# A change to a kernel

A Trainium2 kernel in raw Bass. Each change is traced through the code before it is run; then its result is given, and at the end why.

## The inputs

From the reference program:

~~~python
D_MODEL = 1024
BATCH = 1
SEQ = 256
DEPTH = 1
D_MIX = D_MODEL
ATTN_WIDTH = D_MIX // 2
HGRN_WIDTH = D_MIX - ATTN_WIDTH
ATTN_HEAD_DIM = 64
N_Q_HEADS = ATTN_WIDTH // ATTN_HEAD_DIM
N_KV_HEADS = 2
KV_WIDTH = N_KV_HEADS * ATTN_HEAD_DIM
WINDOW = 128
ATTN_BLOCK = 128
HGRN_HEAD_DIM = 128
N_HGRN_HEADS = HGRN_WIDTH // HGRN_HEAD_DIM
HGRN_CHUNK = 64
N_EXPERTS = 32
TOP_K = 4
D_EXPERT = D_MODEL
SWIGLU_LIMIT = 7.0
SWIGLU_ALPHA = 1.702
LN_EPS = 1e-5
RMS_EPS = 1e-6
DEEPNORM_ALPHA = (2.0 * DEPTH) ** 0.25
DEEPNORM_BETA = (8.0 * DEPTH) ** -0.25
IN_WIDTHS = (ATTN_WIDTH, KV_WIDTH, KV_WIDTH, HGRN_WIDTH, HGRN_WIDTH, HGRN_WIDTH, HGRN_WIDTH, HGRN_WIDTH)
IN_COLS = sum(IN_WIDTHS)
IN_SPLITS = tuple(int(c) for c in np.cumsum(IN_WIDTHS)[:-1])
kernel_name = 'hymba_swa_hgrn2_moe_encoder'
_drawn_inputs = setup_inputs
def setup_inputs(seed: int = 0) -> dict:
    key = jax.random.key(seed)
    ks = jax.random.split(key, 20)
    f32 = jnp.float32
    nrm = lambda k, shape, sc: jax.random.normal(k, shape, f32) * sc
    col_scale = jnp.concatenate([
        jnp.full((w,), sc, f32) for w, sc in zip(
            IN_WIDTHS, (1.0, 1.0, DEEPNORM_BETA, 1.0, DEEPNORM_BETA, 1.0, 1.0, 1.0))])
    return {
        'x': nrm(ks[0], (BATCH, SEQ, D_MODEL), 1.0),
        'emb_ln_g': 1.0 + nrm(ks[1], (D_MODEL,), 0.02),
        'emb_ln_b': nrm(ks[2], (D_MODEL,), 0.02),
        'w_in': nrm(ks[3], (DEPTH, D_MODEL, IN_COLS), D_MODEL ** -0.5) * col_scale,
        'attn_sink': nrm(ks[4], (DEPTH, N_Q_HEADS), 0.5),
        'hgrn_lb_logits': nrm(ks[5], (2, DEPTH + 1, HGRN_WIDTH), 0.1),
        'hgrn_norm_g': 1.0 + nrm(ks[6], (DEPTH, HGRN_WIDTH), 0.02),
        'w_out': nrm(ks[7], (DEPTH, D_MIX, D_MODEL), D_MIX ** -0.5 * DEEPNORM_BETA),
        'ln1_g': 1.0 + nrm(ks[8], (DEPTH, D_MODEL), 0.02),
        'ln1_b': nrm(ks[9], (DEPTH, D_MODEL), 0.02),
        'w_router': nrm(ks[10], (DEPTH, D_MODEL, N_EXPERTS), D_MODEL ** -0.5),
        'b_router': nrm(ks[11], (DEPTH, N_EXPERTS), 0.01),
        'w_up': nrm(ks[12], (DEPTH, N_EXPERTS, D_MODEL, 2 * D_EXPERT), D_MODEL ** -0.5),
        'b_up': nrm(ks[13], (DEPTH, N_EXPERTS, 2 * D_EXPERT), 0.01),
        'w_down': nrm(ks[14], (DEPTH, N_EXPERTS, D_EXPERT, D_MODEL), D_EXPERT ** -0.5 * DEEPNORM_BETA),
        'b_down': nrm(ks[15], (DEPTH, N_EXPERTS, D_MODEL), 0.01),
        'ln2_g': 1.0 + nrm(ks[16], (DEPTH, D_MODEL), 0.02),
        'ln2_b': nrm(ks[17], (DEPTH, D_MODEL), 0.02),
    }
def setup_inputs(seed=0):
    import zlib
    import numpy as np
    out = dict(_drawn_inputs(seed))
    spreads = {}
    factors = {'attn_sink': 4.59,
     'hgrn_norm_g': 4.64,
     'b_router': 2.935,
     'b_up': 8.0,
     'b_down': 8.0,
     'ln2_g': 2.864,
     'ln2_b': 2.874}
    for name, (base, spread) in spreads.items():
        noise = np.random.default_rng([zlib.crc32(name.encode()), seed]).standard_normal(out[name].shape)
        drawn = base * np.exp(spread * noise) if base else spread * noise
        out[name] = __import__('jax').numpy.asarray(drawn.astype(out[name].dtype))
    for name, factor in factors.items():
        out[name] = (out[name] * factor).astype(out[name].dtype)
    return out
~~~

## The kernel

This version passes the check below. Parts that the changes do not touch are left out, as marked.

~~~python
from contextlib import ExitStack
# ... lines 2 to 8 stand in the diff
ACT = mybir.ActivationFunctionType
AX_X = mybir.AxisListType.X
P = 128
TOPK = 4
WINDOW = 128
HG_CHUNK = 64
# ... lines 15 to 19 left out
SLOTS = 64
def counted(eng, sem):
    state = {"n": 0}
    def tick(ins):
        state["n"] += 1
        ins.then_inc(sem, 1)
    def settle():
        eng.wait_ge(sem, state["n"])
    def link(ins):
        tick(ins)
        settle()
    return link, tick, settle, state
def encoder_layer(nc, x, emb_ln_g, emb_ln_b, w_in, attn_sink, hgrn_lb_logits, hgrn_norm_g, w_out,
                  ln1_g, ln1_b, w_router, b_router, w_up, b_up, w_down, b_down, ln2_g, ln2_b, out):
    D = x.shape[2]
    KT = D // P
    TT = x.shape[1] // P
    TOK = TT * P
    NE = w_router.shape[2]
    FF = w_down.shape[2]
# ... lines 40 to 45 left out
    NPASS = NE + TOK * TOPK // (SLOTS + 1) + 1
    NPASS += NPASS % 2
    UPC, DNC = KT, KT // 2
    CHUNKS = UPC + DNC
    CW = 2 * FF
    A0, K0, Q0 = 0, HQ * DH, HQ * DH + 2 * NG * DH
    GROUPS = [("qa", A0, HQ * DH), ("kv", K0, 2 * NG * DH), ("zf0", Q0 + 2 * HW, HW), ("zf1", Q0 + 3 * HW, HW),
              ("qh", Q0, HW), ("ih", Q0 + HW, HW), ("zg", Q0 + 4 * HW, HW)]
# ... lines 54 to 72 stand in the diff
            return half[:, i, :]
        hg = [dict(k=wide(8 + d * 8), C=wide(9 + d * 8), A=wide(10 + d * 8), Dl=wide(11 + d * 8),
# ... lines 75 to 78 left out
        state = ring[:, 2, :].rearrange("p (d i n) -> p d i n", d=2, i=2)
        state3 = ring[:, 3, 0:1024].rearrange("p (d n) -> p d n", d=2)
# ... lines 81 to 90 stand in the diff
        route = hT[:, :, :].rearrange("p k n -> p (k n)")
        hot = route[:, 0:2 * TT * TOPK * NE].rearrange("p (m t j e) -> p m t j e", m=2, t=TT, j=TOPK)
        pick = route[:, 512:512 + TT * SLOTS].rearrange("p (t n) -> p t n", t=TT)
        gpick = route[:, 640:640 + TT * 2 * SLOTS].rearrange("p (t n) -> p t n", t=TT)
# ... lines 95 to 106 stand in the diff
        cat = catm[:, :].rearrange("p (t n) -> p t n", t=TT)
        mixa = sb("mixa", [P, 4 * NH * TOK])
# ... lines 109 to 113 left out
        SIDE = CHUNKS - len(side)
        va = sb("va", [P, TT, P])
        ident = sb("ident", [P, P])
# ... lines 117 to 130 left out
        embT = sb("embT", [P, 2, KT])
# ... lines 132 to 155 left out
        esel = sb("esel", [P, NPASS])
# ... lines 157 to 166 stand in the diff
                 "kpT_ready aT_ready S_ready chunk_used picked put_ps gath_done xg_ready xT_ps actT_ps "
                 "scat_done scat_read put_ready xT_ready actT_ready y_ready glu_ready sig_ready act_ready "
                 "acc_ready stored dve_step act_step pool_step tail_step").split()
        s = {n: sem(n) for n in names}
        win_in = [sem(f"win_in{i}") for i in range(WBUF)]
        proj_read = [sem(f"proj_read{i}") for i in range(len(GROUPS))]
        job_read = [sem(f"job_read{i}") for i in range(4)]
        chunk_in = [sem(f"chunk_in{i}") for i in range(CHUNKS)]
# ... lines 175 to 193 left out
        def job_is_done(eng, j):
            eng.wait_ge(s["job_done"], J[j] + 1)
        def job_is_read(eng, j):
            eng.wait_ge(job_read[J[j] % 4], J[j] // 4 + 1)
        def job_bank(j):
            return bank[J[j] % 4]
        def read(ins, j):
            ins.then_inc(job_read[J[j] % 4], 1)
# ... lines 202 to 205 left out
        def a_of(d):
# ... lines 207 to 218 stand in the diff
            return proj_bank(name, c)[:, :].rearrange("p (h n) -> p h n", h=2)
        def chunk_of(d, i):
            return i if d == 0 else NC - 1 - i
# ... lines 222 to 228 stand in the diff
        def load_chunk(sp, e, c, aside=False):
            dst = side[c - SIDE] if aside else ring[:, c, :]
# ... lines 231 to 245 stand in the diff
                    for i, v in enumerate((emb_ln_g, emb_ln_b)):
                        sp.dma_start(lnp[:, i, :], v.partition_broadcast(P)).then_inc(s["emb_in"], 16)
# ... lines 248 to 255 stand in the diff
            sp.dma_start(lnp[:, 0, :], ln1_g[0].partition_broadcast(P)).then_inc(s["ln1_in"], 16)
            sp.dma_start(lnp[:, 1, :], ln1_b[0].partition_broadcast(P)).then_inc(s["ln1_in"], 16)
# ... lines 258 to 264 left out
            sp.wait_ge(s["job_done"], J["o", 1, 0] + 1)
# ... lines 266 to 269 left out
            load_chunk(sp, 0, 3)
# ... lines 271 to 279 stand in the diff
            sp.wait_ge(s["x1_ready"], 2 * TT)
            sp.dma_start(lnp[:, 0, :], ln2_g[0].partition_broadcast(P)).then_inc(s["ln2_in"], 16)
            sp.dma_start(lnp[:, 1, :], ln2_b[0].partition_broadcast(P)).then_inc(s["ln2_in"], 16)
            def replaces(p, c):
                sp.wait_ge(s["chunk_used"], p * CHUNKS + c + 1)
# ... lines 285 to 300 left out
            npass = sp.value_load(plan[0:1, NPASS:NPASS + 1], min_val=NE, max_val=NPASS - 1)
# ... lines 302 to 313 left out
        def _(pool):
            link, _, _, _ = counted(pool, s["pool_step"])
            const, _, _, _ = counted(pool, s["consts"])
# ... lines 317 to 342 left out
            const(g.iota(part[:, :], pattern=[[0, 1]], base=0, channel_multiplier=1,
# ... lines 344 to 356 stand in the diff
        def _(act):
            a = nc.scalar
            link, tick, settle, _ = counted(act, s["act_step"])
            act.dma_start(rows[0:16, :], hgrn_lb_logits.rearrange("d i (h p) -> (d i h) p", p=P)).then_inc(s["rows_in"], 16)
            act.dma_start(rows[16:24, :], emb_ln_g.rearrange("(k p) -> k p", p=P)).then_inc(s["rows_in"], 16)
            act.dma_start(rows[24:32, :], emb_ln_b.rearrange("(k p) -> k p", p=P)).then_inc(s["rows_in"], 16)
# ... lines 363 to 367 left out
            def turned(kind, t, i):
                job_is_done(act, (kind, t, i))
                read(a.copy(hT[:, 4 * i:4 * i + 4, t * P:(t + 1) * P],
                            job_bank((kind, t, i))[:, :].rearrange("p (k n) -> p k n", k=4)), (kind, t, i))
            act.wait_ge(s["consts"], EPS_CONSTS)
# ... lines 373 to 392 stand in the diff
            act.dma_start(wr[:, :, :], w_router[0].rearrange("(k p) n -> p k n", p=P)).then_inc(s["par_in"], 16)
            act.dma_start(br[:, :], b_router[0].partition_broadcast(P)).then_inc(s["par_in"], 16)
# ... lines 395 to 401 left out
            def log_gate(d):
                act.wait_ge(s["logf_ready"], d + 1)
                a.activation(hg[d]["C"], hg[d]["qe"], ACT.Ln).then_inc(s["logf_in"], 1)
            def exps(d):
                act.wait_ge(s["exps_in"], 2 * d + 1)
                a.activation(hg[d]["qrel"], hg[d]["A"], ACT.Exp).then_inc(s["k_ready"], 1)
                a.activation(hg[d]["krel"], hg[d]["A"], ACT.Exp, scale=-1.0).then_inc(s["k_ready"], 1)
                act.wait_ge(s["exps_in"], 2 * d + 2)
# ... lines 410 to 425 left out
            def k_turned(d):
                job_is_done(act, ("kpT", d, TT - 1))
                for t in range(TT):
                    read(a.copy(kpt(d)[:, t, :], job_bank(("kpT", d, t))[:, :]), ("kpT", d, t))
# ... lines 430 to 447 stand in the diff
            log_gate(1)
            exps(0)
# ... lines 450 to 460 stand in the diff
            sig_out(1)
# ... lines 462 to 491 left out
            def tokens_in(p):
                act.wait_ge(s["gath_done"], p + 1)
                a.copy(xg, bank[0][:, :]).then_inc(s["xg_ready"], 1)
# ... lines 495 to 497 left out
            def expert_pass(p, last=False):
# ... lines 499 to 505 left out
                a.copy(putT[:, :], bank[2][:, 0:TOK]).then_inc(s["put_ready"], 1)
                act.wait_ge(s["actT_ps"], p + 1)
                a.copy(actT, bank[3][:, :]).then_inc(s["actT_ready"], 1)
# ... lines 509 to 522 stand in the diff
                expert_pass(p)
            expert_pass(last_pass, last=True)
# ... lines 525 to 527 left out
        def _(dve):
            v = nc.vector
            link, tick, settle, vstate = counted(dve, s["dve_step"])
# ... lines 531 to 539 left out
            for t in range(TT):
# ... lines 541 to 544 left out
                v.tensor_scalar(X[:, t, :], X[:, t, :], mv[:, t, 0:1], rstd[:, t:t + 1], ALU.subtract,
                                ALU.mult).then_inc(s["h_ready"], 1)
            dve.wait_ge(s["lb_ps"], 1)
            v.tensor_copy(embT[:, :, :], bank[7][:, 16:32].rearrange("p (m k) -> p m k", m=2)).then_inc(s["hT_params"], 1)
            tick(v.tensor_copy(lbt[:, :, :, :], bank[7][:, 0:16].rearrange("p (d i h) -> p d i h", d=2, i=2)))
            dve.wait_ge(s["hT_params"], 1)
# ... lines 551 to 576 stand in the diff
            link(v.tensor_tensor(lbs[:, :, :], lbe[:, :, 0, :], lbe[:, :, 1, :], ALU.add))
# ... lines 578 to 581 left out
            dve.wait_ge(s["emb_in"], 32)
# ... lines 583 to 591 left out
            dve.sem_inc(proj_read[GI["kv"]], 1)
            def cseq(ap):
                return ap.rearrange("p (c n) -> p c n", n=HG_CHUNK)
            def gates(d):
# ... lines 596 to 601 left out
                v.tensor_scalar(B["k"], B["qe"], -1.0, 1.0, ALU.mult, ALU.add).then_inc(s["logf_ready"], 1)
            def rescaled(d):
                B = hg[d]
                dve.wait_ge(s["logf_in"], d + 1)
                way = slice(None, None, -1) if d else slice(None)
                link(v.tensor_tensor_scan(B["C"][:, way], scanm, B["C"][:, way], 0.0, ALU.mult, ALU.add))
                last, ref = (HG_CHUNK - 1, HG_CHUNK // 2) if d == 0 else (0, HG_CHUNK - 1 - HG_CHUNK // 2)
                C3 = cseq(B["C"])
                shape = [P, NH * NC, HG_CHUNK]
                v.tensor_tensor(cseq(B["A"]), C3, C3[:, :, ref:ref + 1].broadcast_to(shape),
                                ALU.subtract).then_inc(s["exps_in"], 1)
# ... lines 613 to 619 stand in the diff
                settle()
                dve.sem_inc(proj_read[GI["qh"]], 1)
            def scaled(d):
                B = hg[d]
                dve.wait_ge(s["k_ready"], 4 * d + 4)
                last = HG_CHUNK - 1 if d == 0 else 0
                tick(v.tensor_copy(decay[:, d, :], cseq(B["qe"])[:, :, last]))
                v.tensor_tensor(B["kp"], B["kp"], B["k"], ALU.mult).then_inc(s["kpT_ready"], 1)
                v.tensor_tensor(B["qrel"], B["qrel"], qhT, ALU.mult).then_inc(s["aT_ready"], 1)
                v.tensor_tensor(B["krel"], B["krel"], B["k"], ALU.mult).then_inc(s["aT_ready"], 1)
                tick(v.memset(a_of(d), 0.0))
                settle()
                v.tensor_tensor(B["qe"], B["qe"], qhT, ALU.mult).then_inc(s["S_ready"], 1)
# ... lines 633 to 656 left out
            def mixed(b):
# ... lines 658 to 668 left out
                dve.sem_inc(job_read[J["pv", b, 0] % 4], 1)
# ... lines 670 to 676 left out
            def states(d, i):
# ... lines 678 to 681 left out
                else:
                    job_is_read(dve, ("kv", d, i - 1))
                    for h in range(NH):
                        w = slice(h * P, (h + 1) * P)
                        ins = v.scalar_tensor_tensor(out=S(d, i)[:, w], in0=S(d, i - 1)[:, w],
                                                     scalar=decay[:, d, h * NC + c:h * NC + c + 1], in1=ps[:, w],
                                                     op0=ALU.mult, op1=ALU.add)
                        if h < NH - 1:
# ... lines 690 to 704 stand in the diff
            q_in()
# ... lines 706 to 712 left out
            mixed(2)
# ... lines 714 to 719 stand in the diff
                dve.wait_ge(s["zg_sig"], t + 1)
                link(v.tensor_tensor(gz[:, t, :], gz[:, t, :], proj_bank("zg", t)[:, :], ALU.mult))
                link(v.tensor_tensor(gz[:, t, :], gz[:, t, :], normg[:, :], ALU.mult))
            dve.sem_inc(proj_read[GI["zg"]], 1)
# ... lines 724 to 726 left out
            for t in range(TT):
# ... lines 728 to 735 left out
                dve.sem_inc(s["rec_cat"], 1)
                dve.sem_inc(job_read[J["o", t, 0] % 4], 1)
# ... lines 738 to 747 left out
            for t in range(TT):
# ... lines 749 to 757 left out
                for n in range(2):
# ... lines 759 to 765 left out
                    v.scalar_tensor_tensor(out=X[:, t, w], in0=X[:, t, w], scalar=rstd[:, t:t + 1],
                                           in1=lnp[:, 1, w], op0=ALU.mult, op1=ALU.add).then_inc(s["x1_ready"], 1)
# ... lines 768 to 770 left out
            dve.sem_inc(s["top_ready"], 1)
# ... lines 772 to 776 left out
            v.tensor_reduce(mask[:, :, :], hot[:, 0, :, :, :].rearrange("p t j e -> p t e j"), AX_X,
                            ALU.add).then_inc(s["mask_ready"], 1)
            dve.wait_ge(s["mask_ready"], 1)
            dve.wait_ge(s["rank_done"], 1)
            link(v.scalar_tensor_tensor(out=key[:, :, :], in0=bank[6][:, 0:TT * NE].rearrange("p (t e) -> p t e", t=TT),
                                        scalar=NOT_HERE, in1=mask[:, :, :], op0=ALU.add, op1=ALU.mult))
            v.tensor_scalar(key[:, :, :], key[:, :, :], -NOT_HERE, None, ALU.add).then_inc(s["key_ready"], 1)
# ... lines 784 to 790 stand in the diff
            for t in range(TT):
# ... lines 792 to 794 left out
            v.tensor_reduce(gate[:, :, :], hot[:, 1, :, :, :].rearrange("p t j e -> p t e j"), AX_X,
                            ALU.add).then_inc(s["gate_ready"], 1)
            link(v.tensor_copy(cnt[:, 0:1], bank[7][0:NE, 0:1]))
            for i in range(1, TOK // SLOTS):
                tick(v.tensor_scalar(cnt[:, i:i + 1], cnt[:, 0:1], float(SLOTS * i + 1), None, ALU.is_ge))
            settle()
# ... lines 801 to 807 stand in the diff
            link(v.scalar_tensor_tensor(out=dlt[:, 2, :], in0=dlt[:, 0, :], scalar=cnt[:, 4:5], in1=dlt[:, 1, :],
# ... lines 809 to 816 stand in the diff
                tick(v.tensor_scalar(acc[:, t, :], X[:, t, :], DEEP_ALPHA, None, ALU.mult))
            dve.wait_ge(s["plan_ps"], 1)
            v.tensor_copy(plan[0:1, 0:NPASS], bank[4][0:1, 0:NPASS]).then_inc(s["plan_ready"], 1)
            v.tensor_scalar(plan[0:1, NPASS:NPASS + 1], bank[4][0:1, NPASS:NPASS + 1], float(NE), None,
                            ALU.add).then_inc(s["plan_ready"], 1)
            v.tensor_scalar(plan[0:1, NPASS + 1:NPASS + 2], bank[4][0:1, NPASS:NPASS + 1], float(NE - 1), None,
                            ALU.add).then_inc(s["plan_ready"], 1)
# ... lines 824 to 826 left out
            dve.sem_inc(s["scat_read"], 1)
            done = vstate["n"]
            def scattered(p, q):
                dve.wait_ge(s["scat_done"], 4 * p + q + 1)
                w = slice((q % 2) * 512, (q % 2) * 512 + 512)
                v.tensor_tensor(acc[:, q // 2, w], acc[:, q // 2, w], bank[4 + q][:, :], ALU.add).then_inc(s["scat_read"], 1)
            def expert_pass(p, here, following, last=False):
                dve.wait_ge(s["put_ps"], p + 1)
                for t in range(TT):
                    v.tensor_scalar(gpick[:, t, :], iota_s[:, :, :].rearrange("p a n -> p (a n)"),
                                    keyp[:, t, here], gatep[:, t, here],
                                    ALU.is_equal, ALU.mult).then_inc(s["picked"], 1)
                dve.wait_ge(s["gath_done"], p + 1)
                dve.wait_ge(s["chunk_used"], p * CHUNKS + 2)
                for t in range(0 if last else TT):
                    v.tensor_scalar(pick[:, t, :], iota_s[:, 0, :], keyp[:, t, following], None,
                                    ALU.is_equal).then_inc(s["picked"], 1)
                if not last:
                    v.tensor_copy(bsel[:, :], esel[:, following].broadcast_to([P, SLOTS])).then_inc(s["picked"], 1)
                for n in range(2):
                    dve.wait_ge(s["chunk_used"], p * CHUNKS + UPC)
# ... lines 848 to 851 left out
                for n in range(2):
# ... lines 853 to 855 left out
                    v.scalar_tensor_tensor(out=lin[:, w], in0=lin[:, w], scalar=1.0, in1=glu[:, w],
                                           op0=ALU.add, op1=ALU.mult).then_inc(s["dve_step"], 1)
                    dve.wait_ge(s["dve_step"], done + 4 * p + 3 + n)
# ... lines 859 to 866 stand in the diff
                    scattered(p, q)
            dve.wait_ge(s["plan_ready"], 3)
            npass = dve.value_load(plan[0:1, NPASS:NPASS + 1], min_val=NE, max_val=NPASS - 1)
# ... lines 870 to 874 left out
            _, t3, s3, _ = counted(dve, s["tail_step"])
            dve.wait_ge(s["ln2_in"], 32)
            for t in range(TT):
                for n in range(2):
                    dve.wait_ge(s["scat_done"], 4 * npass + 2 * t + n + 1)
# ... lines 880 to 882 left out
            for t in range(TT):
# ... lines 884 to 891 left out
                for n in range(2):
                    w = slice(n * 512, n * 512 + 512)
                    v.scalar_tensor_tensor(out=acc[:, t, w], in0=acc[:, t, w], scalar=rstd[:, t:t + 1],
                                           in1=lnp[:, 1, w], op0=ALU.mult, op1=ALU.add).then_inc(s["acc_ready"], 1)
        @block.tensor
        def _(pe):
            mm = nc.tensor.matmul
            tr = nc.tensor.transpose
            pe.wait_ge(s["consts"], IDENT_CONSTS)
# ... lines 901 to 908 left out
            def project(name, half):
                u, g = UI[name, half], GI[name]
                if half == 0 and g == 1:
# ... lines 912 to 931 stand in the diff
                if name in ("zf0", "zf1", "qh", "qa"):
                    ins = products([(proj_bank(name, c)[:, side_by], tiles[c], slice(0, TOK)) for c in range(2)])
# ... lines 934 to 937 left out
                else:
                    ins = products([(proj_bank(name, t)[:, side_by], slice(0, 256), tiles[t]) for t in range(TT)],
                                   columns=False)
                ins.then_inc(s["proj_done"], 1)
            def mix_out(t, part_, n):
                if part_ == 0 and n == 0:
                    pe.wait_ge(proj_read[GI["zg" if t == 0 else "ih"]], 1)
                    pe.wait_ge(s["wout_in"], 32)
# ... lines 946 to 997 left out
            for step in STEPS:
# ... lines 999 to 1048 left out
                elif kind == "pT":
                    pe.wait_ge(s["prob_ready"], d + 1)
                    for q in range(2):
                        for kt in range(TT):
                            src = score[d % 2][:, (2 * i + q) * TOK + kt * P:(2 * i + q) * TOK + (kt + 1) * P]
# ... lines 1054 to 1099 left out
            def passes():
# ... lines 1101 to 1108 left out
                mm(bank[4][0:1, NPASS:NPASS + 1], cnt[:, 4:5], ones[0:NE, 0:1], start=True, stop=True).then_inc(s["plan_ps"], 1)
# ... lines 1110 to 1115 left out
            def gather_turned(p):
                pe.wait_ge(s["xg_ready"], p + 1)
                for i in range(4):
                    ins = tr(bank[1][:, i * P:(i + 1) * P], xg[:, i * P:(i + 1) * P], ident[:, :])
# ... lines 1120 to 1126 stand in the diff
                if c >= SIDE and isinstance(p, int) and p in (0, 2):
                    pe.wait_ge(side_in[c - SIDE], 16 if p == 0 else 32)
                    return side[c - SIDE]
                pe.wait_ge(chunk_in[c], 16 * p + 16 if c < SIDE or not isinstance(p, int) else 16)
                return ring[:, c, :]
            def hidden(p, last):
                pe.wait_ge(s["xT_ready"], p + 1)
                for k in range(KT):
                    wk = weights(p, k)
# ... lines 1136 to 1138 left out
                                     wk[:, c * FF + n * 512:c * FF + (n + 1) * 512], start=(k == 0), stop=(k == KT - 1))
                    ins.then_inc(s["chunk_used"], 1)
# ... lines 1141 to 1151 stand in the diff
                        pe.wait_ge(s["scat_read"], 4 * p + 1)
# ... lines 1153 to 1166 stand in the diff
                for t in range(TT):
                    ins = tr(bank[2][:, t * P:(t + 1) * P], gpick[:, t, :], ident[:, :])
                ins.then_inc(s["put_ps"], 1)
                if last:
# ... lines 1171 to 1177 stand in the diff
                    gather()
                else:
                    keep_warm(bank[0], 4)
                pe.wait_ge(s["actT_ready"], p + 1)
# ... lines 1182 to 1192 stand in the diff
            for t in range(TT):
# ... lines 1194 to 1196 left out
            pe.wait_ge(s["picked"], TT + 1)
            gather()
            pe.sem_inc(s["put_ps"], 1)
# ... lines 1200 to 1204 left out
            for c in range(SIDE, CHUNKS):
                pe.sem_inc(chunk_in[c], 32)
            npass = pe.value_load(plan[0:1, NPASS:NPASS + 1], min_val=NE, max_val=NPASS - 1)
            last_pass = pe.value_load(plan[0:1, NPASS + 1:NPASS + 2], min_val=NE - 1, max_val=NPASS - 2)
# ... lines 1209 to 1215 stand in the diff
        'w_router', 'b_router', 'w_up', 'b_up', 'w_down', 'b_down', 'ln2_g', 'ln2_b']
# ... lines 1217 to 1235 left out
~~~

## The check

Each version is built for the chip and then run in the instruction-level simulator with its race detector on. The run must end, and the outputs must be finite and agree with the reference within bounds. A version can fail by a data race, a semaphore race, a deadlock, NaN or inf, wrong values, a read of memory that it has not written, or a refusal by the build. The simulator fills memory that was never written with NaN and refuses most reads of bytes that still belong to an earlier tile.

## Change 1, to the kernel above

~~~diff
--- before.py
+++ after.py
@@ -2,7 +2,7 @@
 import concourse.bass as bass
 from concourse import mybir
 F32 = mybir.dt.float32
-F32R = mybir.dt.float32r
+BF16 = mybir.dt.bfloat16
 I32 = mybir.dt.int32
 U32 = mybir.dt.uint32
 ALU = mybir.AluOpType
@@ -54,19 +54,15 @@
     GI = {g[0]: n for n, g in enumerate(GROUPS)}
     UNITS = [(n, h) for n, _, w in GROUPS for h in range(w // 256)]
     UI = {u: i for i, u in enumerate(UNITS)}
-    WBUF = 3
+    WBUF = 6
     with ExitStack() as ctx:
         def sb(name, shape, dt=F32):
             return ctx.enter_context(nc.sbuf_tensor(name, shape, dt))
         def sem(name):
             return ctx.enter_context(nc.semaphore(name))
         bank = [ctx.enter_context(nc.psum_tensor(f"bank{i}", [P, 512], F32)) for i in range(8)]
-        with nc.sbuf_tensor("ring_r", [P, CHUNKS, CW], F32R) as ring_r, \
-                nc.sbuf_tensor("wbuf_r", [P, WBUF, 4096], F32R) as wbuf_r, \
-                nc.sbuf_tensor("hT_r", [P, KT, TOK], F32R) as hT_r:
-            pass
         ring = sb("ring", [P, CHUNKS, CW])
-        wbuf = sb("wbuf", [P, WBUF, 4096])
+        wbuf = sb("wbuf", [P, WBUF // 2, 4096])
         hT = sb("hT", [P, KT, TOK])
         half = ring[:, :, :].rearrange("p c (a n) -> p (c a) n", a=2)
         def wide(i):
@@ -81,10 +77,14 @@
         scanm = wide(7)
         def S(d, i):
             return state[:, d, i, :] if i < 2 else state3[:, d, :]
-        bup = wbuf[:, 0, 0:2 * FF]
-        ysb = wbuf[:, 0, 2048:3072]
-        xT = wbuf[:, 0, 3072:3584].rearrange("p (k s) -> p k s", k=KT)
-        actT = wbuf[:, 0, 3584:4096]
+        ysb = wbuf[:, 0, 0:512]
+        xT = wbuf[:, 0, 512:1024].rearrange("p (k s) -> p k s", k=KT)
+        actT = wbuf[:, 0, 1024:1536]
+        bup = wbuf[:, 0, 2048:3072]
+        bup16 = bup.bitcast(BF16)
+        braw = ring[0:3 * NE, 2, :]
+        bsplit = ring[:, 3, 0:1024]
+        bsplit16 = bsplit.bitcast(BF16)
         acc = wbuf[:, 2, 0:TT * D].rearrange("p (t n) -> p t n", t=TT)
         glu, lin, sig, act_ = (wbuf[:, 2, TT * D + i * 512:TT * D + (i + 1) * 512] for i in range(4))
         X = sb("X", [P, TT, D])
@@ -95,12 +95,8 @@
         keyp, gatep = (route[:, o:o + TT * NPASS].rearrange("p (t n) -> p t n", t=TT) for o in (1024, 1152))
         keyT = route[0:NE, 1280:1280 + TOK]
         dlt = route[0:NE, 1536:1536 + 3 * NPASS].rearrange("p (i n) -> p i n", i=3)
-        h_high = ring_r[:, 2, :].rearrange("p (k n) -> p k n", k=KT)
-        h_low = hT_r
-        def w_part(u, which):
-            return wbuf_r[:, u % WBUF, which * 2048:(which + 1) * 2048]
         def w_raw(u):
-            return wbuf[:, u % WBUF, 0:2048]
+            return wbuf[:, u % WBUF // 2, u % 2 * 2048:(u % 2 + 1) * 2048]
         lnp = sb("lnp", [P, 2, D])
         kpad = lnp[:, 0, :].rearrange("p (g o n) -> p g o n", g=NG, o=2)
         catm = sb("cat", [P, TT * D])
@@ -157,10 +153,11 @@
         base = sb("base", [NE, NPASS])
         plan = sb("plan", [1, NPASS + 2], I32)
         xg = dist[:, :, :].rearrange("p t n -> p (t n)")
-        bsel = sb("bsel", [P, SLOTS])
+        bsel = sb("bsel", [P, SLOTS], BF16)
+        trio = sb("trio", [P, NE])
         putT = sb("putT", [P, TOK])
-        names = ("x_in0 x_in1 emb_in rows_in high_act high_dve low_ready h_split ln1_in ln2_in par_in "
-                 "wout_in bias_in zeroed consts h_ready lb_ps proj_done job_done logf_ready logf_in exps_in "
+        names = ("x_in0 x_in1 emb_in rows_in ln1_in ln2_in par_in "
+                 "wout_in bias_in braw_in bup_split bup_in zeroed consts h_ready lb_ps proj_done job_done logf_ready logf_in exps_in "
                  "k_ready var_ready std_ready zg_sig mx_ready prob_ready attn_cat rec_cat rms_std mix_half "
                  "mix_done hT_params x1_ready logit_done top_ready g4_ready mask_ready gate_ready "
                  "rank_done ex_ready route_done key_ready sel_ready plan_ps plan_ready lbm_ready lb_exp "
@@ -207,12 +204,6 @@
             return hg[d]["A"][:, 0:TT * NH * HG_CHUNK].rearrange("p (t h n) -> p t h n", t=TT, h=NH)
         def unit_is_done(eng, name, half=1):
             eng.wait_ge(s["proj_done"], UI[name, half if (name, 1) in UI else 0] + 1)
-        BY_DVE = (9, 10)
-        def high_is_ready(eng, u):
-            if u in BY_DVE:
-                eng.wait_ge(s["high_dve"], BY_DVE.index(u) + 1)
-            else:
-                eng.wait_ge(s["high_act"], u + 1 - sum(b < u for b in BY_DVE))
         def tiles_of(ap, c):
             return ap.rearrange("p (h c n) -> p c h n", h=2, c=2)[:, c]
         def pair(name, c):
@@ -222,7 +213,7 @@
         w_in_v = w_in[0].rearrange("(k p) n -> p k n", p=P)
         w_out_v = w_out[0].rearrange("(k p) n -> p k n", p=P)
         up_v = w_up[0].rearrange("e (k p) n -> e k p n", p=P)
-        dn_v = w_down[0].rearrange("e (a i p) n -> e i p a n", a=2, p=P)
+        dn_v = w_down[0].rearrange("e (i p a) n -> e i p (a n)", p=P, a=2)
         x_v = x[0].rearrange("(t p) n -> p t n", p=P)
         out_v = out[0].rearrange("(t p) n -> p t n", p=P)
         block = ctx.enter_context(nc.Block())
@@ -231,15 +222,16 @@
             if c < UPC:
                 src = up_v[e, c] if isinstance(e, int) else up_v[bass.ds(e, 1), c].rearrange("a p n -> (a p) n")
             else:
-                dst = dst.rearrange("p (a n) -> p a n", a=2)
-                src = dn_v[e, c - UPC] if isinstance(e, int) else \
-                    dn_v[bass.ds(e, 1), c - UPC].rearrange("o p a n -> (o p) a n")
+                src = dn_v[e, c - UPC] if isinstance(e, int) else dn_v[bass.ds(e, 1), c - UPC].rearrange("o p n -> (o p) n")
             sp.dma_start(dst, src).then_inc(side_in[c - SIDE] if aside else chunk_in[c], 16)
         @block.sync
         def _(sp):
             for t in range(TT):
                 sp.dma_start(X[:, t, :], x_v[:, t, :]).then_inc(s[f"x_in{t}"], 16)
             for u, (name, h) in enumerate(UNITS):
+                if u == WBUF:
+                    for i in range(3):
+                        sp.dma_start(braw[i * NE:(i + 1) * NE, :], b_up[0]).then_inc(s["braw_in"], 16)
                 if u >= WBUF:
                     sp.wait_ge(s["proj_done"], u - WBUF + 1)
                 if u == 2:
@@ -248,8 +240,11 @@
                 c0 = GROUPS[GI[name]][1] + 256 * h
                 sp.dma_start(w_raw(u).rearrange("p (k n) -> p k n", k=KT),
                              w_in_v[:, :, c0:c0 + 256]).then_inc(win_in[u % WBUF], 16)
+            sp.wait_ge(s["proj_done"], 8)
+            sp.wait_ge(s["bup_split"], 7)
+            sp.dma_start(bup, bsplit).then_inc(s["bup_in"], 16)
             for i in range(2):
-                sp.wait_ge(s["proj_done"], len(UNITS) - 2 + i)
+                sp.wait_ge(s["proj_done"], len(UNITS) - 3 + 2 * i)
                 sp.dma_start(wbuf[:, 1 + i, :].rearrange("p (k n) -> p k n", k=4),
                              w_out_v[:, 4 * i:4 * i + 4, :]).then_inc(s["wout_in"], 16)
             sp.wait_ge(s["attn_cat"], len(BATCH))
@@ -271,9 +266,9 @@
             load_chunk(sp, 0, SIDE + 3, aside=True)
             sp.wait_ge(s["job_done"], J["catT", 3, 0] + 1)
             load_chunk(sp, 0, SIDE + 4, aside=True)
-            sp.wait_ge(s["zeroed"], 2)
-            sp.dma_start(bup[0:NE, :], b_up[0]).then_inc(s["bias_in"], 16)
-            sp.dma_start(ysb[0:NE, :], b_down[0]).then_inc(s["bias_in"], 16)
+            sp.wait_ge(s["zeroed"], 1)
+            for c in range(2):
+                sp.dma_start(ysb[c * SLOTS:c * SLOTS + NE, :], b_down[0][:, c * 512:(c + 1) * 512]).then_inc(s["bias_in"], 16)
             for c in range(SIDE, CHUNKS):
                 if c not in EARLY:
                     load_chunk(sp, 1, c)
@@ -344,13 +339,18 @@
                    allow_small_or_imprecise_dtypes=True))
             const(g.memset(esel[:, :], 0.0))
             const(g.memset(putT[:, :], 0.0))
-            low, _, _, _ = counted(pool, s["low_ready"])
-            for u in range(len(UNITS)):
-                high_is_ready(pool, u)
-                low(g.tensor_tensor(w_part(u, 0), w_raw(u), w_part(u, 1).bitcast(F32), ALU.subtract))
+            split, _, _, _ = counted(pool, s["bup_split"])
+            second, third = slice(NE, 2 * NE), slice(2 * NE, 3 * NE)
+            split(g.memset(bsplit[3 * NE:P, :], 0.0))
+            pool.wait_ge(s["braw_in"], 48)
+            split(g.tensor_copy(bsplit16[0:3 * NE, :], braw))
+            split(g.tensor_tensor(braw, braw, bsplit16[0:3 * NE, :], ALU.subtract))
+            split(g.tensor_copy(bsplit16[second, :], braw[second, :]))
+            split(g.tensor_copy(bsplit16[third, :], braw[third, :]))
+            split(g.tensor_tensor(braw[third, :], braw[third, :], bsplit16[third, :], ALU.subtract))
+            split(g.tensor_copy(bsplit16[third, :], braw[third, :]))
             zero, _, _, _ = counted(pool, s["zeroed"])
             pool.wait_ge(s["proj_done"], len(UNITS))
-            zero(g.memset(bup, 0.0))
             zero(g.memset(ysb, 0.0))
         CONSTS, EPS_CONSTS, IDENT_CONSTS = 12, 2, 3
         @block.scalar
@@ -373,20 +373,17 @@
             preload(ACT.Sqrt)
             for t in range(TT):
                 ln_std(0, t)
-            def high(u):
-                act.wait_ge(win_in[u % WBUF], 16 * (u // WBUF + 1))
-                a.copy(w_part(u, 1), w_raw(u)).then_inc(s["high_act"], 1)
-            high(0)
             act.wait_ge(s["hT_params"], 1)
             for t in range(TT):
                 job_is_done(act, ("hT", t, 0))
                 for k in range(4):
                     ins = a.activation(hT[:, k, t * P:(t + 1) * P], job_bank(("hT", t, 0))[:, k * P:(k + 1) * P],
                                        ACT.Identity, bias=embT[:, 1, k:k + 1], scale=embT[:, 0, k:k + 1])
-                    tick(ins)
-                settle()
-                read(a.copy(h_high[:, 0:4, t * P:(t + 1) * P], hT[:, 0:4, t * P:(t + 1) * P]), ("hT", t, 0))
-            high(1)
+                    if k < 3:
+                        tick(ins)
+                    if k == 2:
+                        settle()
+                read(ins, ("hT", t, 0))
             preload(ACT.Exp)
             act.dma_start(sink[:, :], attn_sink[0].partition_broadcast(P)).then_inc(s["par_in"], 16)
             act.dma_start(normg[:, :], hgrn_norm_g[0].partition_broadcast(P)).then_inc(s["par_in"], 16)
@@ -430,18 +427,13 @@
             def sig_out(t):
                 unit_is_done(act, "zg")
                 a.activation(gz[:, t, :], proj_bank("zg", t)[:, :], ACT.Sigmoid).then_inc(s["zg_sig"], 1)
-            high(2)
             unit_is_done(act, "qa")
             q4 = qaT.rearrange("p j n -> p (j n)")
             tick(a.copy(tiles_of(q4, 0), pair("qa", 0)))
             a.copy(tiles_of(q4, 1), pair("qa", 1)).then_inc(proj_read[GI["qa"]], 1)
-            for u in (3, 4, 5, 6):
-                high(u)
             sig_gate(0)
-            high(7)
             log_gate(0)
             probs(0)
-            high(8)
             sig_gate(1)
             probs_turned(0)
             probs(1)
@@ -450,11 +442,9 @@
             probs(2)
             probs_turned(1)
             exps(1)
-            high(11)
             probs(3)
             probs_turned(2)
             k_turned(0)
-            high(12)
             k_turned(1)
             probs_turned(3)
             sig_out(0)
@@ -509,14 +499,13 @@
                 if not last:
                     tokens_in(p + 1)
                 act.wait_ge(s["chunk_used"], (p + 1) * CHUNKS)
-                for n in range(1 if last else 2):
-                    a.copy(ysb[:, n * 512:(n + 1) * 512], bank[2 + n][:, :]).then_inc(s["y_ready"], 1)
+                a.copy(ysb, bank[2][:, :]).then_inc(s["y_ready"], 1)
             tokens_in(0)
             preload(ACT.Sigmoid)
             act.wait_ge(s["plan_ready"], 3)
             act.wait_ge(s["bias_in"], 32)
             act.sem_inc(s["put_ready"], 1)
-            act.sem_inc(s["y_ready"], 2)
+            act.sem_inc(s["y_ready"], 1)
             last_pass = act.value_load(plan[0:1, NPASS + 1:NPASS + 2], min_val=NE - 1, max_val=NPASS - 2)
             expert_pass(0)
             with act.Fori(1, last_pass) as p:
@@ -551,26 +540,19 @@
             for t in range(TT):
                 job_is_done(dve, ("hT", t, 1))
                 for k in range(4):
-                    tick(v.tensor_scalar(hT[:, 4 + k, t * P:(t + 1) * P], job_bank(("hT", t, 1))[:, k * P:(k + 1) * P],
-                                         embT[:, 0, 4 + k:5 + k], embT[:, 1, 4 + k:5 + k], ALU.mult, ALU.add))
-                for k in range(4):
-                    ins = v.tensor_scalar(h_high[:, 4 + k, t * P:(t + 1) * P], job_bank(("hT", t, 1))[:, k * P:(k + 1) * P],
+                    ins = v.tensor_scalar(hT[:, 4 + k, t * P:(t + 1) * P], job_bank(("hT", t, 1))[:, k * P:(k + 1) * P],
                                           embT[:, 0, 4 + k:5 + k], embT[:, 1, 4 + k:5 + k], ALU.mult, ALU.add)
                     if k < 3:
                         tick(ins)
-                settle()
+                    if k == 2:
+                        settle()
                 read(ins, ("hT", t, 1))
-            for t in range(TT):
-                tt = slice(t * P, (t + 1) * P)
-                for i in range(2):
-                    k4 = slice(4 * i, 4 * i + 4)
-                    job_is_read(dve, ("hT", t, i))
-                    v.tensor_tensor(h_low[:, k4, tt], hT[:, k4, tt], h_high[:, k4, tt].bitcast(F32),
-                                    ALU.subtract).then_inc(s["h_split"], 1)
             link(v.tensor_tensor(lbs[:, :, :], lbt[:, :, 0, :], lbt[:, :, 1, :], ALU.max))
             v.tensor_tensor(lbe[:, :, :, :], lbt[:, :, :, :],
                             lbs[:, :, :].unsqueeze(2).broadcast_to([P, 2, 2, NH]), ALU.subtract).then_inc(s["lbm_ready"], 1)
             dve.wait_ge(s["consts"], CONSTS)
+            link(v.tensor_tensor(trio[:, :], ident[:, 0:NE], ident[:, NE:2 * NE], ALU.add))
+            link(v.tensor_tensor(trio[:, :], trio[:, :], ident[:, 2 * NE:3 * NE], ALU.add))
             link(v.scalar_tensor_tensor(out=dist[:, :, :], in0=dist[:, :, :], scalar=-1.0, in1=dist[:, :, :],
                                         op0=ALU.mult, op1=ALU.min))
             dve.wait_ge(s["lb_exp"], 1)
@@ -613,7 +595,6 @@
                 v.tensor_tensor(cseq(B["Dl"]), C3[:, :, last:last + 1].broadcast_to(shape), C3,
                                 ALU.subtract).then_inc(s["exps_in"], 1)
             def q_in():
-                high(10)
                 unit_is_done(dve, "qh")
                 tick(v.tensor_copy(tiles_of(qhT, 0), pair("qh", 0)))
                 tick(v.tensor_copy(tiles_of(qhT, 1), pair("qh", 1)))
@@ -690,15 +671,11 @@
                             tick(ins)
                 read(ins, ("kv", d, i))
             dve.wait_ge(s["par_in"], 64)
-            def high(u):
-                dve.wait_ge(win_in[u % WBUF], 16 * (u // WBUF + 1))
-                v.tensor_copy(w_part(u, 1), w_raw(u)).then_inc(s["high_dve"], 1)
             gates(0)
             scores(0)
             rescaled(0)
             scores(1)
             gates(1)
-            high(9)
             mixed(0)
             scores(2)
             rescaled(1)
@@ -714,6 +691,7 @@
             masked(0)
             masked(1)
             mixed(3)
+            dve.wait_ge(s["bup_in"], 16)
             states(0, 0)
             states(1, 0)
             for t in range(TT):
@@ -784,7 +762,7 @@
             dve.wait_ge(s["key_ready"], 1)
             for t in range(TT):
                 v.tensor_scalar(pick[:, t, :], iota_s[:, 0, :], key[:, t, 0:1], None, ALU.is_equal).then_inc(s["picked"], 1)
-            v.tensor_copy(bsel[:, :], ident[:, 0:1].broadcast_to([P, SLOTS])).then_inc(s["picked"], 1)
+            v.tensor_copy(bsel[:, :], trio[:, 0:1].broadcast_to([P, SLOTS])).then_inc(s["picked"], 1)
             dve.wait_ge(s["g4_ready"], TT)
             link(v.reciprocal(gs[:, :], gs[:, :]))
             link(v.tensor_tensor(g4[:, :, :], g4[:, :, :], gs[:, :].unsqueeze(2).broadcast_to([P, TT, TOPK]), ALU.mult))
@@ -801,7 +779,8 @@
             v.tensor_reduce(cnt[:, 4:5], cnt[:, 1:4], AX_X, ALU.add).then_inc(s["ex_ready"], 1)
             dve.wait_ge(s["route_done"], 1)
             tick(v.tensor_copy(keyT, bank[5][0:NE, 0:TOK]))
-            tick(v.tensor_copy(putT[0:NE, :], bank[5][0:NE, TOK:2 * TOK]))
+            for c in range(2):
+                tick(v.tensor_copy(putT[c * SLOTS:c * SLOTS + NE, :], bank[5][0:NE, TOK:2 * TOK]))
             link(v.tensor_scalar(cnt[:, 5:6], bank[7][0:NE, 1:2], float(NE), None, ALU.add))
             link(v.tensor_scalar(dlt[:, 0, :], iota_s[0:NE, 0, 0:NPASS], cnt[:, 5:6], None, ALU.subtract))
             link(v.tensor_scalar(dlt[:, 1, :], dlt[:, 0, :], 0.0, None, ALU.is_ge))
@@ -809,8 +788,9 @@
                                         op0=ALU.is_lt, op1=ALU.mult))
             link(v.tensor_scalar(dlt[:, 0, :], dlt[:, 0, :], 1.0, -float(SLOTS), ALU.add, ALU.mult))
             tick(v.tensor_tensor(base[:, :], dlt[:, 0, :], dlt[:, 2, :], ALU.mult))
-            tick(v.tensor_copy(esel[0:NE, NE:NPASS], dlt[:, 2, NE:NPASS]))
-            tick(v.tensor_copy(esel[0:NE, 0:NE], ident[0:NE, 0:NE]))
+            for i in range(3):
+                tick(v.tensor_copy(esel[i * NE:(i + 1) * NE, NE:NPASS], dlt[:, 2, NE:NPASS]))
+            tick(v.tensor_copy(esel[:, 0:NE], trio[:, :]))
             settle()
             dve.sem_inc(s["sel_ready"], 1)
             for t in range(TT):
@@ -859,8 +839,6 @@
                     dve.wait_ge(s["sig_ready"], 2 * p + n + 1)
                     v.tensor_tensor(act_[:, w], lin[:, w], sig[:, w], ALU.mult).then_inc(s["act_ready"], 1)
                 if last:
-                    dve.wait_ge(s["chunk_used"], (p + 1) * CHUNKS)
-                    v.tensor_copy(ysb[:, 512:1024], bank[3][:, :]).then_inc(s["y_ready"], 1)
                     return
                 dve.wait_ge(s["scat_read"], 4 * p + 1)
                 for q in range(4):
@@ -912,20 +890,13 @@
                     pe.wait_ge(s["lbm_ready"], 1)
                 if half == 0 and g >= 2:
                     pe.wait_ge(proj_read[g - 2], 1)
-                w_low, w_high = (w_part(u, i).rearrange("p (k n) -> p k n", k=KT) for i in range(2))
+                w = w_raw(u).rearrange("p (k n) -> p k n", k=KT)
+                pe.wait_ge(win_in[u % WBUF], 16 * (u // WBUF + 1))
                 def products(outs, columns=True):
-                    for i, (wp, hp) in enumerate(((w_high, h_high), (w_high, h_low), (w_low, h_high))):
-                        if i == 0:
-                            high_is_ready(pe, u)
-                        elif i == 1 and u == 0:
-                            pe.wait_ge(s["h_split"], 2 * TT)
-                        elif i == 2:
-                            pe.wait_ge(s["low_ready"], u + 1)
-                        for k in range(KT):
-                            for out, wc, hc in outs:
-                                ops = (wp[:, k, wc], hp[:, k, hc])
-                                ins = mm(out, *(ops if columns else ops[::-1]), start=(i == 0 and k == 0),
-                                         stop=(i == 2 and k == KT - 1))
+                    for k in range(KT):
+                        for out, wc, hc in outs:
+                            ops = (w[:, k, wc], hT[:, k, hc])
+                            ins = mm(out, *(ops if columns else ops[::-1]), start=(k == 0), stop=(k == KT - 1))
                     return ins
                 tiles = [slice(i * P, (i + 1) * P) for i in range(2)]
                 side_by = slice(half * 256, half * 256 + 256)
@@ -1120,7 +1091,8 @@
                 ins.then_inc(s["xT_ps"], 1)
             def scatter(start=True, stop=True):
                 for q in range(4):
-                    mm(bank[4 + q][:, :], putT[:, (q // 2) * P:(q // 2 + 1) * P], ysb[:, (q % 2) * 512:(q % 2 + 1) * 512],
+                    r = slice((q % 2) * SLOTS, (q % 2 + 1) * SLOTS)
+                    mm(bank[4 + q][:, :], putT[r, (q // 2) * P:(q // 2 + 1) * P], ysb[r, :],
                        start=start, stop=stop).then_inc(s["scat_done"], 1)
             NPICK = 2 * TT + 1
             def weights(p, c):
@@ -1141,11 +1113,11 @@
                     if k == 0:
                         if isinstance(p, int) and p == 0:
                             places()
-                            pe.wait_ge(s["bias_in"], 32)
+                            pe.wait_ge(s["bup_in"], 16)
                         for n in range(2):
                             for c in range(2):
                                 mm(bank[n][c * SLOTS:(c + 1) * SLOTS, :], bsel[:, :],
-                                   bup[:, c * FF + n * 512:c * FF + (n + 1) * 512], start=False, stop=False)
+                                   bup16[:, c * FF + n * 512:c * FF + (n + 1) * 512], start=False, stop=False)
                     if isinstance(p, int) and (p, k) == (0, 4):
                         passes()
                     if last and k == 3:
@@ -1153,14 +1125,14 @@
                         for q in range(4):
                             mm(bank[4 + q][:, :], ident[:, :], acc[:, q // 2, (q % 2) * 512:(q % 2 + 1) * 512],
                                start=True, stop=False)
-                        pe.wait_ge(s["y_ready"], 2 * p + 2)
+                        pe.wait_ge(s["y_ready"], p + 1)
                         pe.wait_ge(s["put_ready"], p + 1)
                         scatter(start=False, stop=False)
             def expert_pass(p, last=False):
                 hidden(p, last)
                 if not last:
                     pe.wait_ge(s["scat_read"], 4 * p + 1)
-                    pe.wait_ge(s["y_ready"], 2 * p + 2)
+                    pe.wait_ge(s["y_ready"], p + 1)
                     pe.wait_ge(s["put_ready"], p + 1)
                     scatter()
                 pe.wait_ge(s["picked"], NPICK * p + TT + 1 + TT)
@@ -1171,7 +1143,7 @@
                     keep_warm(bank[3], 12)
                 pe.wait_ge(s["act_ready"], 2 * p + 2)
                 for i in range(4):
-                    ins = tr(bank[3][:, i * P:(i + 1) * P], act_[:, i * P:(i + 1) * P], ident[:, :])
+                    ins = tr(bank[3][:, i * P:(i + 1) * P], act_[:, (i // 2) * 256 + i % 2:(i // 2 + 1) * 256:2], ident[:, :])
                 ins.then_inc(s["actT_ps"], 1)
                 if not last:
                     pe.wait_ge(s["picked"], NPICK * p + 2 * TT + 2 + TT)
@@ -1182,11 +1154,12 @@
                 pe.wait_ge(s["put_ready"], p + 2)
                 for i in range(DNC):
                     wk = weights(p, UPC + i)
-                    for n in range(2):
+                    for a in range(2):
+                        at = (i % 2 * 2 + a) * P + i // 2 * SLOTS
                         for c in range(2):
-                            ins = mm(bank[2 + n][c * SLOTS:(c + 1) * SLOTS, :], actT[:, i * P + c * SLOTS:i * P + (c + 1) * SLOTS],
-                                     wk[:, c * D + n * 512:c * D + (n + 1) * 512],
-                                     start=(i == 0), stop=(i == DNC - 1))
+                            ins = mm(bank[2][c * SLOTS:(c + 1) * SLOTS, :], actT[:, at:at + SLOTS],
+                                     wk[:, a * D + c * 512:a * D + (c + 1) * 512],
+                                     start=(i == 0 and a == 0), stop=(i == DNC - 1 and a == 1))
                     ins.then_inc(s["chunk_used"], 1)
                     if i == 1 and not last:
                         gather_turned(p + 1)
@@ -1209,7 +1182,7 @@
             with pe.Fori(3, last_pass) as p:
                 expert_pass(p)
             expert_pass(last_pass, last=True)
-            pe.wait_ge(s["y_ready"], 2 * npass + 2)
+            pe.wait_ge(s["y_ready"], npass + 1)
             pe.wait_ge(s["put_ready"], npass + 1)
             scatter(start=False)
 _INS = ['x', 'emb_ln_g', 'emb_ln_b', 'w_in', 'attn_sink', 'hgrn_lb_logits', 'hgrn_norm_g', 'w_out', 'ln1_g', 'ln1_b',
~~~

### Trace

1. The hunks in order.
- Imports: F32R goes, BF16 comes.
- WBUF goes from 3 to 6. `wbuf` is `[P, 3, 4096]`, and the f32r alias tensors go.
- `bup`, `ysb`, `xT`, `actT` move inside `wbuf[:, 0]`. New: `braw` (ring 2, rows 0-95), `bsplit` (ring 3, cols 0-1023) and bf16 views.
- `w_raw` uses half slots, and `w_part`, `h_high`, `h_low` go.
- `bsel` becomes bf16, `trio` is new, and the semaphore names change.
- `dn_v` becomes `(i p a)`.
- SP: braw loads, a bup copy, wout waits 10 and 12, and b_down in two halves.
- Pool: a bias split in place of the low parts.
- ACT: no `high`, direct hT writes, one y copy.
- DVE: the same for hT, plus trio, a `bup_in` wait, putT twice, esel three times, no y copy.
- PE: fp32 products, K=64 scatter, bf16 bias matmul, stepped transpose, a new down loop, new y counts.

2. Weight slots. The units are qa 0-1, kv 2, zf0 3-4, zf1 5-6, qh 7-8, ih 9-10, zg 11-12. `u % WBUF // 2` parses as `(u % 6) // 2`. u=0 gives slot 0 low, u=7 slot 0 high, u=12 slot 0 low. SP waits `proj_done` >= u-5: for u=6 that is 1 (unit 0 done), for u=12 it is 7 (unit 6 done). PE waits `win_in[u % WBUF]` for `16 * (u // WBUF + 1)`, which is 48 for u=12 and equals three loads. The slots are ordered.

3. Does any later tenant of wbuf arrive early? `bup` is in slot 0 high (units 1, 7) and waits for 8, so unit 7 is done. The wout half in wbuf 1 held units 2, 3, 8, 9 and waits for 10. wbuf 2 held 4, 5, 10, 11 and waits for 12. `ysb` in slot 0 low (0, 6, 12) is cleared after 13. Every count covers its last reader.

4. hT readiness. The `h_split` wait is removed with the `high` waits. For each job, k=0,1,2 tick, `settle()` follows k=2, and k=3 carries `read(ins, ...)`. So `job_read` implies that all four columns are written and the bank is read. Where does PE wait for it? The printed body of `project` has no such wait for unit 0. The old first group read `h_high`, guarded there only by `high_act` >= 1, which `high(0)` gave before any `h_high` write; the ordering of `h_high` must therefore sit in an unprinted PE line, most plausibly on `job_read` of the hT jobs. That line is left out. The same increments now cover hT.
DVE's `lbt` tick is still settled by the first k=2 settle.

5. Bias split on Pool. `split` waits after each instruction. The memset of rows 96-127 is 1, then `braw_in` 48 = 3 x 16. The copy is 2, the subtraction on 96 rows 3, second copy 4, third copy 5, third subtraction 6, third copy 7. SP waits `bup_split` 7. Rows 0-31 hold the high part, 32-63 the middle, 64-95 the rest. 2048 bf16 values fill 1024 fp32 words, so the views fit. Starts 0, 32, 64, 96 are quadrant starts, and no PSUM is touched.

6. Can the states meet braw or bsplit? `state` is ring 2 and `state3` is ring 3, cols 0-1023. `dve.wait_ge(s["bup_in"], 16)` stands before `states(0, 0)`; bup_in follows all splits and the read of bsplit. Ring 2 held `h_high` until the last projection, so no other early tenant is likely; uses of `wide(6)` in the omitted lines cannot be seen. Does the wait close a cycle? SP reaches the copy after `proj_done` 7 and needs 8; unit 7 needs only `proj_read` of zf0, which `sig_gate(0)` gives. Pool needs only braw. No cycle.

7. Bias matmul. `bsel` and `bup16` are both bf16 over 128 rows. `trio` is the sum of three ident column blocks, so column e has ones at e, e+32, e+64, and rows 96+ are zero. One-hot values are exact in bf16, and the three parts add to about fp32. It comes after the k=0 weights with start=True, so start=False accumulates. PE waits `bup_in` 16. For later passes `esel` gets trio for 0-31 and three copies of `dlt[:, 2]` beyond. Would another esel reader contract over 128 rows and count three times? The readers in `passes()` are left out; `keyT`, `base` and `cnt` span NE rows, which suggests but does not prove a 0:NE slice.

8. Down layout. act_ row c*64+s, column m holds index c*512+m: the old pairing, `(a i p)` with actT offset `i * P + c * SLOTS`, shows it. New block j transposes columns (j//2)*256+2p+j%2, 128 of them for either parity (1 to 255 for odd). PE takes j=(i%2)*2+a and slot half i//2, giving (i//2)*512+(i%2)*256+2p+a = 256i+2p+a. `dn_v` row is (i*128+p)*2+a, the same. For i=3, a=1, p=127 both give 1023.

9. Output. bank 2 rows c*64.. receive columns c*512... start is set at i=0, a=0 for both c; the Trainium skill's PSUM page states that first_mm clears by bank and quadrant, and the two c cover quadrants 0-1 and 2-3. Neither clears the other.

10. Scatter. putT comes from gpick, whose iota repeats twice, so both 64-row halves hold the same map; K=64 with `r` selects the column half. For the bias step, putT and ysb are filled at rows 0-31 and 64-95 with zeros between from the memsets. Row tiles 0 and 64 write banks 4+q; q=0 and q=1 differ in bank, and each bank always sees the same r, so the row-tile collision that the Trainium skill's PSUM page warns of does not arise among scatters. The ident matmuls fill the whole array, and a full-height tile shares rows with either half.

11. y counts. ACT's first increment gives 1 after bias_in 32. Pass 0 waits 1, its copy gives 2, pass 1 waits 2, the end waits npass+1. ACT overwrites ysb in pass p after `chunk_used` (p+1)*12, which follows scatter in PE order. Bank 2 is rewritten by the next put transposes only after the y_ready wait, in `hidden` at k=3 for the last pass. DVE's removed wait guarded only its own bank 3 copy.

12. Neighbours. `zeroed` 1 matches one memset. Space barely changes: trio +128 bytes, bsel -128. Semaphores net +2. `dlt` to esel starts at 0, 32, 64 with 32 rows; one input, legal. The fp32 products keep or improve precision.

13. Nothing printed fails. The riskiest new access is the bias staging in ring 2 and 3 against the states, closed by `dve.wait_ge(s["bup_in"], 16)`. What remains open is unprinted: esel readers, wide(6), and the builder's acceptance of a width-changing bitcast. The forecast is a pass.

Verdict before the run: it passes the check (chance of passing: 80 in 100).

### Result

The version passed the check. It also gave the right result on a Trainium2 chip.

## Why change 1 passed

A near version failed with a data race:

~~~text
RaceCondition: Single-core race (core 0)
WRITE(ring) without proper synchronization with prior op READ(ring) which is Pool instruction #28, but this WRITE is only synchronized with Pool instructions through #24.
Prior Instruction I-370 :  PL TensorCopy wait:S[bup_split]>=3 out=[dt.bfloat16@ring_set+1585152:[[49152, 32], [1, 2048]]] in=[dt.float32@ring_set+790528:[[24576, 32], [1, 2048]]]  update:S[bup_split]++1
Current Instruction I-863 : DVE TensorCopy wait:S[job_done]>=33 out=[dt.float32@ring_set+4096:[[24576, 128], [1, 512]]] in=[dt.float32@bank0_set:[[512, 128], [1, 512]]]  update:S[job_read0]++1
~~~

From that version to this one:

~~~diff
--- before.py
+++ after.py
@@ -692,4 +692,5 @@
             masked(1)
             mixed(3)
+            dve.wait_ge(s["bup_in"], 16)
             states(0, 0)
             states(1, 0)
~~~

The bias staging could most easily have broken. `braw` is `ring[0:3 * NE, 2, :]` and `bsplit` lies in `ring[:, 3, 0:1024]`. The recurrence states use the same bytes: `state` is ring 2 and `state3` is ring 3.

What holds is the chain `split` (seven increments), then SP's `sp.wait_ge(s["bup_split"], 7)`, the copy `sp.dma_start(bup, bsplit)`, its 16 on `bup_in`, and `dve.wait_ge(s["bup_in"], 16)` before `states(0, 0)`. It covers Pool's accesses and the DMA's read of `bsplit`.

The near version lacks only that wait. I-370 waits for `bup_split` 3, so it is the fourth split instruction. Its input offset 790528 is 32 x 24576 + 4096: ring 2 from partition 32, `braw[second, :]`. I-863 writes 512 columns from offset 4096, the start of ring 2, out of bank 0. That is likely the copy in `states(0, 0)`, whose line is not printed.

DVE was ordered with Pool only through #24, while the read is #28. `job_done` orders the PE job, not Pool's split. The rule comes from the message: a write must be synchronized with the earlier read of its bytes. The Trainium skill's overview likewise calls unsynced concurrent access to the same memory a real hazard.

The trace in hindsight. The forecast was right. Step 6 decided it and names the very line the near version lacks.

Two steps overstate. Step 6, "unit 7 needs only `proj_read` of zf0": PE also waits for `win_in[1]` at 32, and the earlier zf0 and zf1 units wait for the reads of qa and kv. No cycle follows. Step 4, "before any `h_high` write": `high(0)` preceded ACT's writes, but no printed line ordered it before DVE's.

Steps 4, 6, 7 and 13 leaned on left-out lines: the hT wait on PE, uses of `wide(6)`, the `esel` readers, and `sig_gate(0)`. The pass settles those for this version, the width-changing bitcast among them.

To carry over. When a change stages data in a buffer that later phases reuse, check that the first later writer waits for the last staging access, including the DMA that drains it; a wait on the producer of the new data does not cover that unless the producer is itself ordered after that access.
